# A change to a kernel

A Trainium2 kernel in Tile. Each change is traced through the code before it is run; then its result is given, and at the end why.

## The inputs

From the reference program:

~~~python
D_MODEL = 1024
BATCH = 1
SEQ = 1024
DEPTH = 1
A_HEADS = 8
A_HEAD_DIM = 64
A_WIDTH = A_HEADS * A_HEAD_DIM
IDX_HEADS = 8
IDX_DIM = 32
INDEX_TOPK = 256
SPARSE_Q_BLOCK = 64
N_BUCKETS = 32
MAX_DISTANCE = 128
B_HEADS = 4
B_KEY_DIM = 64
B_VAL_DIM = 128
B_KEY_WIDTH = B_HEADS * B_KEY_DIM
B_WIDTH = B_HEADS * B_VAL_DIM
GATE_RANK = 16
GATE_TEMP = 16.0
GLA_CHUNK = 64
MIX_WIDTH = A_WIDTH + B_WIDTH
PROJ_SPLITS = (A_WIDTH, A_WIDTH, A_WIDTH,
               IDX_HEADS * IDX_DIM, IDX_DIM, IDX_HEADS,
               B_KEY_WIDTH, B_KEY_WIDTH, B_WIDTH,
               GATE_RANK, B_WIDTH)
PROJ_WIDTH = 3 * A_WIDTH + IDX_HEADS * IDX_DIM + IDX_DIM + IDX_HEADS + 2 * B_KEY_WIDTH + B_WIDTH + GATE_RANK + B_WIDTH
N_GROUPS = 4
EXPERTS_PER_GROUP = 8
N_EXPERTS = N_GROUPS * EXPERTS_PER_GROUP
EXPERT_TOPK = 2
D_EXPERT = 256
EPS = 1e-6
kernel_name = "hymba_dsa_gla_hier_moe_layer"
_drawn_inputs = setup_inputs
def setup_inputs(seed: int = 0) -> dict:
    key = jax.random.key(seed)
    ks = jax.random.split(key, 20)
    f32 = jnp.float32
    nrm = lambda k, shape, scale: jax.random.normal(k, shape, f32) * scale
    return {
        "x": nrm(ks[0], (BATCH, SEQ, D_MODEL), 1.0),
        "norm1_g": 1.0 + nrm(ks[1], (DEPTH, D_MODEL), 0.01),
        "w_in": nrm(ks[2], (DEPTH, D_MODEL, PROJ_WIDTH), D_MODEL ** -0.5),
        "q_norm_g": 1.0 + nrm(ks[3], (DEPTH, A_HEAD_DIM), 0.01),
        "k_norm_g": 1.0 + nrm(ks[4], (DEPTH, A_HEAD_DIM), 0.01),
        "rel_bias": nrm(ks[5], (N_BUCKETS, A_HEADS), 0.5),
        "gla_gate_w2": nrm(ks[6], (DEPTH, GATE_RANK, B_KEY_WIDTH), GATE_RANK ** -0.5),
        "gla_gate_b": nrm(ks[7], (DEPTH, B_KEY_WIDTH), 0.1),
        "gla_out_norm_g": 1.0 + nrm(ks[8], (DEPTH, B_VAL_DIM), 0.01),
        "w_out": nrm(ks[9], (DEPTH, MIX_WIDTH, D_MODEL), MIX_WIDTH ** -0.5),
        "norm2_g": 1.0 + nrm(ks[10], (DEPTH, D_MODEL), 0.01),
        "w_router_group": nrm(ks[11], (DEPTH, D_MODEL, N_GROUPS), D_MODEL ** -0.5),
        "b_router_group": nrm(ks[12], (DEPTH, N_GROUPS), 0.01),
        "w_router_expert": nrm(ks[13], (DEPTH, D_MODEL, N_EXPERTS), D_MODEL ** -0.5),
        "b_router_expert": nrm(ks[14], (DEPTH, N_EXPERTS), 0.01),
        "w_exp_gate": nrm(ks[15], (DEPTH, N_EXPERTS, D_MODEL, D_EXPERT), D_MODEL ** -0.5),
        "w_exp_up": nrm(ks[16], (DEPTH, N_EXPERTS, D_MODEL, D_EXPERT), D_MODEL ** -0.5),
        "w_exp_down": nrm(ks[17], (DEPTH, N_EXPERTS, D_EXPERT, D_MODEL), D_EXPERT ** -0.5),
    }
def setup_inputs(seed=0):
    import zlib
    import numpy as np
    out = dict(_drawn_inputs(seed))
    spreads = {}
    factors = {'norm1_g': 2.768,
     'q_norm_g': 8.0,
     'k_norm_g': 8.0,
     'gla_out_norm_g': 4.208,
     'norm2_g': 3.089,
     'b_router_group': 4.868,
     'b_router_expert': 4.497}
    for name, (base, spread) in spreads.items():
        noise = np.random.default_rng([zlib.crc32(name.encode()), seed]).standard_normal(out[name].shape)
        drawn = base * np.exp(spread * noise) if base else spread * noise
        out[name] = __import__('jax').numpy.asarray(drawn.astype(out[name].dtype))
    for name, factor in factors.items():
        out[name] = (out[name] * factor).astype(out[name].dtype)
    return out
~~~

## The kernel

This version passes the check below. Parts that the changes do not touch are left out, as marked.

~~~python
from contextlib import ExitStack
from statistics import NormalDist
import numpy as np
import concourse.bass as bass
import concourse.tile as tile
from concourse import mybir
from concourse._compat import with_exitstack
F32 = mybir.dt.float32
F32R = mybir.dt.float32r
F16 = mybir.dt.float16
BF = mybir.dt.bfloat16
I32 = mybir.dt.int32
U8 = mybir.dt.uint8
AF = mybir.ActivationFunctionType
OP = mybir.AluOpType
AX = mybir.AxisListType
PSUM = bass.MemoryType.PSUM
DRAM = bass.MemoryType.DRAM
P = 128
S = 1024
D = 1024
NT = S // P
KC = D // P
EPS = 1e-6
QA, KA, VA, IQ, GLR, QB, KB, VB, RG = 0, 512, 1024, 1536, 2856, 1832, 2088, 2344, 2872
TOPK = 256
TARGET = 252.0
NSEARCH = 7
NROUND = 5
MASKE = ('GV', 'GV', 'GV', 'GV', 'GV', 'GV', 'GV', 'VV')
NEG = -1e30
MARK = -3e38
OUTSIDE = -2e38
MARK_T = -2.5e38
CAP = 96
NE = 32
WBUFS = 9
XBUFS = 2
MT = 1
H2 = 2
STEPS = (4, 9, 24, 46, 47)
SPLIT0 = 'GVGGGGGV'
HOLD = (0, 0, 1, 1, 2, 2, 2, 3)
AHEAD = (1, 4)
SLT = 4
RING = (4, 2)
LAG = 2
LAST = [(1, 29), (1, 30), (0, 31), (1, 31)]
DEEP = 4
MULT = ('VVVGGVVV', 'VVVVVVVV')
BY_VR = ('GVVVGVGV', 'GGVGGGGG')
BY_QKV = ('GGGGGGGG', 'GGGGGGGG')
THEN = ((0, 1), (-1,), (2,), ())
HELD = (12, 2, 3, 1)
FIRST = 2
AFTER = (3, 3, 4, 4, 4, 5, 5, 5, 6, 6, 7, 7)
GATE = (2, 2)
YLAST = 2
UNITS_U = 'VVVGVVVV'
UNITS_D = ' V V'
DELAY = 34
QK2 = 2
QKS = 1
QKE = 'VVGV'
SPLITO = 'GGGVGVGG'
OUTLAST = 6
RF = (0.8, 130)
SPLIT_AT = (0, 0, 0, 0, 0, 0, 0, 1)
OPAT = (0, 3)
SHARE = (None, (1, 1, 1, 1, 1, 1, 0.85, 1.3), (1, 1, 1, 1, 1, 1, 0.85, 1.3), (1, 1, 1, 1, 1, 1, 1, 1.3))
ROOM = (2.2, 2.8, 3.15, 3.3)
OROOM = (0, 0, 0, 6000, 6000, 6000, 6000, 6000, 0)
LOG_FLOOR = -21.0 * 16.0
LEVELS = (64, 32, 16, 8)
BUCKET_START = [0, 1, 2, 3, 4, 5, 6, 7, 8, 9, 10, 11, 12, 13, 14, 15, 16, 19, 21, 24, 27, 31, 35, 40, 46, 52, 59,
                67, 77, 87, 99, 113]
CF_ZQ = 0
CF_CS = CF_ZQ + 6
CF_TOK = CF_CS + 6
CF_IOTA8 = CF_TOK + NT
CF_FILL = CF_IOTA8 + 8
CF_STEP = CF_FILL + NT
CF_IDENT = CF_STEP + 4
CF_EPS = CF_IDENT + P
CF_N = CF_EPS + 2
CH_TRI = 0
CH_ONE = P
CH_IOTA = 2 * P
CH_N = CH_IOTA + NE
# ... lines 90 to 121 left out
def layer(ctx, tc, x, norm1_g, w_in, q_norm_g, k_norm_g, rel_bias, gla_gate_w2, gla_gate_b, gla_out_norm_g, w_out,
# ... lines 123 to 125 left out
    V, A, G, T = nc.vector, nc.scalar, nc.gpsimd, nc.tensor
    def f32(ap):
        return ap.bitcast(F32)
    A.preload_act_table_set("natural_log_exp_and_others")
    const = ctx.enter_context(tc.tile_pool(name="const", bufs=1, side="left"))
    p_psum = ExitStack()
    psum = p_psum.enter_context(tc.tile_pool(name="psum", bufs=2, space=PSUM))
    n_mm, n_tp = 3, 2
    dram = ctx.enter_context(tc.tile_pool(name="dram", bufs=1, space=DRAM))
    def ps_pj():
        return psum.tile([P, 512], F32, tag="pj", name="pj", bufs=2)
    def ps_tp():
        return psum.tile([P, 4, P], F32, tag="tp", name="tp", bufs=n_tp)
    def ps_mm():
        return psum.tile([P, 512], F32, tag="mm", name="mm", bufs=n_mm)
    def ps_po():
        return psum.tile([P, 512], F32, tag="po", name="po", bufs=1)
    def rsqrt(pool, y, ss, scale, bias, n, eng=None):
        e = eng or V
        u = pool.tile([P, n], F32, name="rs_u", tag=f"rs_u{n}")
        w = pool.tile([P, n], F32, name="rs_w", tag=f"rs_w{n}")
        A.activation(w, ss, AF.Ln, scale=scale, bias=eps[bias])
        A.activation(w, w, AF.Exp, scale=-0.5)
# ... lines 149 to 163 left out
    cf = const.tile([P, CF_N], F32, name="cf")
    nc.sync.dma_start(cf, con[:, :CF_N])
    ident = cf[:, CF_IDENT:CF_IDENT + P]
    eps = {EPS: cf[:, CF_EPS:CF_EPS + 1], 64 * EPS: cf[:, CF_EPS + 1:CF_EPS + 2]}
    ch = const.tile([P, CH_N], F16, name="ch")
    g1 = const.tile([P, KC], F32, name="g1")
    gs = const.tile([P, 5], F32, name="gs")
    gvo, gb, gqk, gk_ = gs[:, 0:1], gs[:, 1:3], gs[:, 3:4], gs[:, 4:5]
    rb = const.tile([32, 8], F32, name="rb")
    rstd = const.tile([P, NT], F32, name="rstd")
    nrstd = const.tile([P, NT], F32, name="nrstd")
    ssq = const.tile([P, NT], F32, name="ssq")
    h2d = dram.tile([S, D + NE], F32, name="h2d")
    skrow = dram.tile([8, 384], F32, name="skrow")
    skew = dram.tile([P, 8, 384], F32, name="skew")
    mixd = [dram.tile([P, KC, P], F32, name=f"mixd{t}") for t in range(NT)]
    rtp = ctx.enter_context(tc.tile_pool(name="rtp", bufs=1, side="left"))
    sel = rtp.tile([P, NT, NE], F16, name="sel")
    gates_k = rtp.tile([P, NT, NE], F32, name="gates_k")
    p_hold = ExitStack()
    hold = [p_hold.enter_context(tc.tile_pool(name=f"hold{i}", bufs=HOLD.count(i) * (i % 2 + 1), side="left"))
            for i in range(4)]
    def two_parts(t):
        pool = hold[HOLD[t]]
        if HOLD[t] % 2:
            return [pool.tile([P, D], F32R, name="w4", tag="w4") for _ in range(2)]
        w = pool.tile([P, 2, D], F32R, name="w8", tag="w8")
        return [w[:, 0], w[:, 1]]
    p_mask = ExitStack()
    mkp = p_mask.enter_context(tc.tile_pool(name="mkp", bufs=1, side="left"))
    gm = mkp.tile([P, 5, P], U8, name="gm")
    w2 = mkp.tile([16, 256], F32, name="w2")
    glr = mkp.tile([P, NT, 16], F32, name="glr")
    maskb = mkp.tile([P, NT * (NT + 1) // 2 * P], BF, name="maskb")
    def mask(t, a=0, b=None):
        o = t * (t + 1) // 2 * P
        return maskb[:, o + a:o + ((t + 1) * P if b is None else b)]
    p_h = ExitStack()
    wp = p_h.enter_context(tc.tile_pool(name="wp", bufs=WBUFS, side="right"))
    hT = []
    p2 = ExitStack()
    gqp = p2.enter_context(tc.tile_pool(name="gqp", bufs=10, side="right"))
    p1 = ExitStack()
    scp = p1.enter_context(tc.tile_pool(name="scp", bufs=1, side="left"))
    acc = {t: scp.tile([P, (t + 1) * P], F32, name=f"acc{t}") for t in range(2, NT)}
    p1b = ExitStack()
    idp = p1b.enter_context(tc.tile_pool(name="idp", bufs=2, side="left"))
    p1c = ExitStack()
    w1p = p1c.enter_context(tc.tile_pool(name="w1p", bufs=1, side="right"))
    def load_w(pieces, pool=None, width=384, by="GGGGGGGG"):
        wh, wl = [], []
        for kk in range(0, KC, 2):
            raw = wp.tile([P, 2, 384], F32, tag="wr", name="wr", bufs=3)[:, :, :width]
# ... lines 217 to 221 left out
            for k in range(2):
                a = (pool or wp).tile([P, width], F32R, tag=f"wh{kk + k}" if pool else "wh", name="wh")
                b = (pool or wp).tile([P, width], F32R, tag=f"wl{kk + k}" if pool else "wl", name="wl")
# ... lines 225 to 229 left out
    def project_steps(t, w, done, width=384):
        wh, wl = w
        ps = ps_pj()
        for k in range(KC):
            hh, hl = hT[t][0][:, k], hT[t][1][:, k]
            for i, (x_, y_) in enumerate(((hh, wh), (hh, wl), (hl, wh))):
                T.matmul(ps[:, :width], x_, y_[k], start=(k == 0 and i == 0), stop=(k == KC - 1 and i == 2))
                if k == KC - 1 and i == 2:
                    done(ps)
                yield width * 0.43
    def project(t, w, width=384):
        out_ = []
        for _ in project_steps(t, w, out_.append, width):
            pass
        return out_[0]
    def prepare(t):
        xt = idp.tile([P, D], F32, name="xt", tag="big", bufs=3)
        nc.sync.dma_start(xt, x[0, t * P:(t + 1) * P])
        hT.append([w.rearrange("p (k t) -> p k t", k=KC) for w in two_parts(t)])
        sq = idp.tile([P, D], BF, name="sq", tag="sq", bufs=1)
        for hf in range(2):
# ... lines 251 to 254 left out
            xs = idp.tile([P, 4, P], F32, name="xs", tag="xs")
# ... lines 256 to 259 left out
        A.activation(sq, xt, AF.Square, accum_out=ssq[:, c])
# ... lines 261 to 275 left out
    k4T = idp.tile([P, S], F32R, name="k4T", bufs=1)
    iww = idp.tile([P, NT, 8], F32, name="iww", bufs=1)
    q4Ts = {}
    prs = {}
    def index_evac(t, pj):
        pr = prs[t] = idp.tile([P, 312], F32, name="pr", tag="pr")
        A.activation(pr, pj[:, :312], AF.Copy, scale=rstd[:, t:t + 1])
        V.tensor_scalar(iww[:, t], pr[:, 288:296], 0.0625, None, op0=OP.mult)
    def index_operands(t):
        pr = prs[t]
        k4 = idp.tile([P, 2, 2, 32], F32R, name="k4", tag="k4")
# ... lines 287 to 295 left out
        q4 = idp.tile([P, 8, 2, 2, 32], F32R, name="q4", tag="q4", bufs=1)
# ... lines 297 to 301 left out
        q4T = idp.tile([P, 8, P], F32R, name="q4T", tag="q4T", bufs=3)
# ... lines 303 to 309 left out
    st = {n: scp.tile([P, 6], F32, name="st_" + n) for n in ("mean", "sd")}
    def score_sums(t):
        m = t * P
        j = slice(t - 2, t - 1)
        A.activation(mask(t, 0, m), acc[t][:, :m], AF.Copy, accum_out=st["mean"][:, j])
        G.tensor_scalar(st["mean"][:, j], st["mean"][:, j], 1.0 / m, None, op0=OP.mult)
        G.tensor_copy(mask(t, m), acc[t][:, m:])
        jk = idp.tile([P, D], BF, name="sq", tag="sq", bufs=1)
        A.activation(jk[:, :m], acc[t][:, :m], AF.Square, scale=m ** -0.5, accum_out=st["sd"][:, j])
    def score_steps(t):
        q4T = q4Ts[t]
        L = (t + 1) * P
        for h in range(8):
            rl = idp.tile([P, S], F32, name="rl", tag="big", bufs=3)
# ... lines 324 to 336 left out
    def qkv_load(p):
        c = p * P
        return load_w([(QB + c, P), (KB + c, P), (VB + 2 * c, P)], by=BY_QKV[p])
    def vr_load(p):
        c = p * P
        return load_w([(VB + 2 * c + P, P), (RG + 2 * c, 2 * P)], by=BY_VR[p])
    def evac_qkv(p, t, pj):
        gq[p, t] = gqp.tile([P, 384], F32, name="gq", tag="gq", bufs=9)
        A.activation(gq[p, t], pj[:, :384], AF.Copy, scale=rstd[:, t:t + 1])
    def evac_vr(p, t, pj):
        g = pools["gvp"].tile([P, 384], F32, name="gv", tag="gv", bufs=NT)
        gv[p, t] = g
        A.activation(g[:, :P], pj[:, :P], AF.Copy, scale=rstd[:, t:t + 1])
        e = g[:, P:]
        A.activation(e, pj[:, P:384], AF.Exp, scale=nrstd[:, t:t + 1])
        A.activation(e, e, AF.Ln, bias=1.0)
        A.activation(e, e, AF.Exp, scale=-1.0)
        V.scalar_tensor_tensor(e, pj[:, P:384], rstd[:, t:t + 1], e, op0=OP.mult, op1=OP.mult)
    def project_qkv(p, t, w):
        evac_qkv(p, t, project(t, w))
    def project_vr(p, t, w):
        evac_vr(p, t, project(t, w))
    for t in range(2, NT):
        prepare(t)
    craw = idp.tile([P, CH_N + 5 * P], F32, name="craw", tag="big", bufs=3)
# ... lines 362 to 367 left out
    def relative_bias():
        ps = ps_pj()
        T.matmul(ps[:8, :384], rb, bkt, start=True, stop=True)
        A.activation(sk, ps[:8, :384], AF.Copy, scale=-1.0)
        nc.sync.dma_start(skrow, sk)
        nc.sync.dma_start(skew, skrow[None].to_broadcast([P, 8, 384]))
    def filler():
# ... lines 375 to 381 left out
        pools["gvp"] = p2.enter_context(tc.tile_pool(name="gvp", bufs=1, side="right"))
# ... lines 383 to 415 left out
    glp = p2.enter_context(tc.tile_pool(name="glp", bufs=1, side="right"))
    srp = p1.enter_context(tc.tile_pool(name="srp", bufs=2, side="left"))
    st.update({n: srp.tile([P, 6], F32, name="st_" + n, bufs=1) for n in
               "v c lo hi clo chi num den w tmp".split()})
    gei = srp.tile([P, 6], I32, name="gei", bufs=1)
    lti = srp.tile([P, 6], I32, name="lti", bufs=1)
# ... lines 422 to 433 left out
    def search(it):
        for t in range(2, NT):
            j = t - 2
            jk = srp.tile([P, S], BF, name="jb", tag="jb")
# ... lines 438 to 467 left out
    nbad = const.tile([P, 1], F32, name="nbad")
    def search_end():
# ... lines 470 to 475 left out
        zero = srp.tile([P, P], F32, name="zero", tag="zero", bufs=1)
# ... lines 477 to 483 left out
    def make_mask(t):
        j = t - 2
        L = (t + 1) * P
        m8 = srp.tile([P, 8], F32, name="m8", tag="m8")
        k8 = srp.tile([P, 8], F32, name="k8", tag="k8")
        kp = srp.tile([P, 8], I32, name="kp", tag="kp")
        b1 = srp.tile([P, S], F32, name="b1", tag="jk")
# ... lines 491 to 497 left out
        b2 = srp.tile([P, S], F32, name="b2", tag="jk")
        V.match_replace(b2[:, :L], k8, b1[:, :L], MARK)
        V.tensor_scalar(mask(t), b2[:, :L], MARK_T, -NEG, op0=OP.is_gt, op1=OP.mult)
    st_s = [glp.tile([P, P], F32, name=f"st_s{p}") for p in range(2)]
    at = [glp.tile([P, 2, 2, P], F32, name=f"at{i}") for i in range(1)]
    for a in at:
        G.memset(a, 0.0)
    def halves(ap, h):
        v = ap.rearrange("p a t -> p (a t)").rearrange("p (n s) -> p n s", s=2 * h)
        return v[:, :, :h], v[:, :, h:]
    def by_head():
        return [ps_mm()[:, :2 * P].rearrange("p (i t) -> p i t", i=2) for _ in range(2)]
    stage, gla_out = {}, {}
    def run(g):
        for _ in g:
            pass
    def weave(main, fill):
        room = 0
        for ns in main:
            room += ns
            while room > 0:
                ns = next(fill, None)
                if ns is None:
                    room = 0
                    break
                room -= ns
    def gla1(p, u):
        ts = (2 * u, 2 * u + 1)
        tp = ps_tp()
        for i, t in enumerate(ts):
            T.transpose(tp[:, i], gq[p, t][:, 0:P], ident)
            T.transpose(tp[:, 2 + i], gq[p, t][:, P:2 * P], ident)
        qk = glp.tile([P, 4, P], F32, name="qk", tag="qk", bufs=2)
        A.activation(qk, tp, AF.Copy)
        qT, kTt = qk[:, 0:2], qk[:, 2:4]
        zp = ps_tp()
        for i, t in enumerate(ts):
            T.transpose(zp[:16, 2 + i], glr[:, t], ident)
        glT = glp.tile([16, 2, P], F32, name="glT", tag="glT")
        A.activation(glT, zp[:16, 2:4], AF.Copy)
        yield 700
        T.matmul(zp[:, 0:2].rearrange("p a t -> p (a t)"), w2[:, p * P:(p + 1) * P],
                 glT.rearrange("p a t -> p (a t)"), start=True, stop=True)
        zb = glp.tile([P, 2, P], F32, name="zb", tag="zb")
        l = glp.tile([P, 2, P], F32, name="l", tag="l")
        A.activation(zb, zp[:, 0:2], AF.Identity, bias=gb[:, p:p + 1])
        A.activation(l, zb, AF.Abs)
        A.activation(l, l, AF.Exp, scale=-1.0)
        A.activation(l, l, AF.Ln, bias=1.0)
# ... lines 547 to 549 left out
        b = glp.tile([P, 2, P], F32, name="b", tag="b")
        bc = glp.tile([P, 2, P], F32, name="bc", tag="bc")
# ... lines 552 to 554 left out
        dd = glp.tile([P, 6, 2, P], F32, name="dd", tag="dd", bufs=2)
        for i, h in enumerate(LEVELS):
            b0, b1 = halves(b, h)
            d0, d1 = halves(dd[:, i], h)
# ... lines 559 to 565 left out
        en = glp.tile([P, 2, P], F32, name="en", tag="en", bufs=2)
        A.activation(en, dd[:, 5], AF.Exp, scale=-0.0625)
        A.activation(dd, dd, AF.Exp, scale=0.0625)
        eb = glp.tile([P, 2, P], F32, name="eb", tag="eb", bufs=2)
        A.activation(eb, b, AF.Exp, scale=0.0625)
        el = glp.tile([P, 2], F32, name="el", tag="el", bufs=2)
        V.tensor_copy(el, eb[:, :, P - 1])
        on = [G if c == "G" else V for c in MULT[p]]
        for i, h in enumerate(LEVELS):
            e0, e1 = halves(dd[:, i], h)
            on[i].tensor_tensor(e0, halves(kTt, h)[0], e0, op=OP.mult)
            on[i].tensor_tensor(e1, halves(qT, h)[1], e1, op=OP.mult)
        kd, qd, qc, kc = dd[:, 4], eb, dd[:, 5], en
        on[4].tensor_tensor(kd, kTt, kd, op=OP.mult)
        on[5].tensor_tensor(qd, qT, qd, op=OP.mult)
        on[6].tensor_tensor(qc, qT, qc, op=OP.mult)
        on[7].tensor_tensor(kc, kTt, kc, op=OP.mult)
        stage[p, u] = dd, qd, qc, kc, kd, el
        yield 100
    def gla2(p, u):
        ts = (2 * u, 2 * u + 1)
        dd, qd, qc, kc, kd, el = stage.pop((p, u))
        a = at[0]
        rows = (slice(0, 64), slice(64, 128))
        for lv in range(5):
            pav = by_head()
            for i in range(2):
                for h in range(2):
                    if lv < 4:
                        n = LEVELS[lv]
                        T.matmul(pav[h][:, i, :64].rearrange("p (n s) -> p n s", s=n), dd[rows[h], lv, i],
                                 dd[rows[h], lv, i].rearrange("p (n s) -> p n s", s=2 * n)[:, :, n:],
                                 start=True, stop=True)
                    else:
                        T.matmul(pav[h][:, i], kc[rows[h], i], qc[rows[h], i], start=True, stop=True)
            for h in range(2):
                if lv < 4:
                    m = 64 // n
                    V.copy_predicated(
                        a[:, h].rearrange("p i (n s) -> p i n s", s=2 * n)[:, :, :, n:],
                        gm[:, lv].rearrange("p (n s) -> p n s", s=2 * n)[:, None, :, n:].to_broadcast([P, 2, m, n]),
                        pav[h][:, :, :64].rearrange("p i (n s) -> p i n s", s=n))
                else:
                    V.copy_predicated(a[:, h], gm[:, lv, None, :].to_broadcast([P, 2, P]), pav[h])
            yield 500
            if lv == 1 and p in gla_out:
                gla_out.pop(p)()
        tk = ps_tp()
        for i in range(2):
            T.transpose(tk[:, i], kd[:, i], ident)
        kt = glp.tile([P, 2, P], F32, name="kt", tag="kt")
        A.activation(kt, tk[:, 0:2], AF.Copy)
        yield 400
        po = by_head()
        s = st_s[p]
        for i, t in enumerate(ts):
            vals = (gq[p, t][:, 2 * P:], gv[p, t][:, :P])
            for h in range(2):
                T.matmul(po[h][:, i], a[:, h, i], vals[h], start=True, stop=(t == 0))
            for h in range(2):
                if t > 0:
                    T.matmul(po[h][:, i], qd[rows[h], i], s[rows[h]], start=False, stop=True)
            if t < NT - 1:
                pst = ps_tp()
                for h in range(2):
                    T.matmul(pst[rows[h], 0], kt[:, i, rows[h]], vals[h], start=True, stop=True)
                if t == 0:
                    V.tensor_copy(s, pst[:, 0])
# ... lines 634 to 636 left out
        ms = glp.tile([P, 4], F32, name="ms", tag="ms")
        sq = glp.tile([P, P], F32, name="gsq", tag="gsq")
        for i in range(2):
            for h in range(2):
                A.activation(sq, po[h][:, i], AF.Square, accum_out=ms[:, 2 * i + h:2 * i + h + 1])
        rsqrt(glp, ms, ms, 1.0 / P, 64 * EPS, 4)
        o = glp.tile([P, 4, P], F32, name="o", tag="qk", bufs=2).rearrange("p (i h) d -> p i h d", i=2)
        for i, t in enumerate(ts):
            for h in range(2):
                V.scalar_tensor_tensor(o[:, i, h], po[h][:, i], ms[:, 2 * i + h:2 * i + h + 1],
                                       gv[p, t][:, P + h * P:2 * P + h * P], op0=OP.mult, op1=OP.mult)
        def finish():
            tp = ps_tp()
            for i in range(2):
                for h in range(2):
                    T.transpose(tp[:, 2 * i + h], o[:, i, h], ident)
            oT = glp.tile([P, 4, P], F32, name="oT", tag="qk", bufs=2)
            A.activation(oT, tp, AF.Copy, scale=gvo)
            for i, t in enumerate(ts):
                nc.sync.dma_start(mixd[t][:, 4 + 2 * p:6 + 2 * p], oT[:, 2 * i:2 * i + 2])
        gla_out[p] = finish
    run(gla1(0, 0))
    search(0)
# ... lines 660 to 684 left out
    nb16 = const.tile([P, 1], F16, name="nb16")
# ... lines 686 to 688 left out
    flag = const.tile([1, 1], I32, name="flag")
    V.tensor_copy(flag, pf[0:1, 0:1])
    rv = nc.vector.value_load(flag[0:1, 0:1], min_val=0, max_val=6 * P)
    with tc.If(rv > 0):
        for t in range(2, NT):
            m8 = srp.tile([P, 8], F32, name="fm8", tag="m8")
# ... lines 695 to 700 left out
    ap1 = p_att.enter_context(tc.tile_pool(name="ap1", bufs=1, side="left"))
    kT = [ap1.tile([P, 2, S], F32R, name="kT0", tag="kT0"), None]
    va = [ap1.tile([P, NT, P], F32, name="va0", tag="va0"), None]
    bts = {}
    def load_bias(p, pool):
        bts[p] = pool.tile([P, 2, 256], F32, name="bt", tag="bt")
        for i in range(2):
            src = bass.AP(tensor=skew.tensor, offset=skew.offset + (2 * p + i) * 384 + 127,
                          ap=[[8 * 384 - 1, P], [1, 256]])
            nc.sync.dma_start(bts[p][:, i], src)
    def a_load(p):
        return load_w([(QA + p * P, P), (KA + p * P, P), (VA + p * P, P)])
    qparts, qk2s = {}, {}
    clock, due = [0], []
    def attention_norm(p, t, pj):
        qk = ap1.tile([P, 4, 64], F32, name="aqk", tag="aqk")
        A.activation(qk.rearrange("p h d -> p (h d)"), pj[:, :256], AF.Copy, scale=rstd[:, t:t + 1])
        A.activation(va[p % 2][:, t], pj[:, 256:384], AF.Copy, scale=rstd[:, t:t + 1])
        sq = ap1.tile([P, 4, 64], F32, name="asq", tag="asq")
        A.activation(sq, qk, AF.Square)
        sm = ap1.tile([P, 4], F32, name="asm", tag="asm")
        V.tensor_reduce(sm, sq, axis=AX.X, op=OP.add)
        rsqrt(ap1, sm, sm, 1.0 / 64, EPS, 4)
        qk2 = qk2s[p, t] = ap1.tile([P, 4, 2, 64], F32, name="qk2", tag="qk2", bufs=QK2)
# ... lines 725 to 727 left out
    def attention_operands(p, t):
        qk2 = qk2s.pop((p, t))
        tp = ps_tp()
        for h in range(4):
            T.transpose(tp[:, h], qk2[:, h].rearrange("p a d -> p (a d)"), ident)
        qp = ap1.tile([P, 2, 2, P], F32R, name="qp", tag="qp", bufs=8)
        qparts[p, t] = qp
        if QKS and p:
            qks = atp.tile([P, 4, P], F32, name="qks", tag="qks", bufs=QKS)
# ... lines 737 to 740 left out
            (A.copy if QKE[0] == "A" else eng[QKE[0]].tensor_copy)(qp[:, 0], qks[:, 0:2])
            (A.copy if QKE[1] == "A" else eng[QKE[1]].tensor_copy)(dst, qks[:, 2:4])
# ... lines 743 to 750 left out
    def attention_projections(p):
        w = a_load(p)
        for t in range(NT):
            if p == 3 and 0 < t <= OUTLAST + 1:
                split_out(t - 1, [wp.tile([P, 2, 384], F32, tag="wr", name="wr", bufs=3).rearrange(
                    "p k c -> p (k c)")[:, :512] for _ in range(2)])
            for ns in project_steps(t, w, lambda ps: attention_norm(p, t, ps)):
                yield ns
                clock[0] += 1
                if due and due[0] <= clock[0]:
                    due.pop(0)
                    attention_operands(*list(qk2s)[0])
                    yield 440
    def gla_fill(w):
        for t in range(4, NT):
            yield from project_steps(t, w, lambda ps: evac_vr(1, t, ps))
        load_bias(0, ap1)
        yield from attention_projections(0)
    def gla_main():
        for u in range(4):
            for ns in gla2(1, u):
                yield ns * ROOM[u]
            if u < 2:
                yield from gla1(1, u + 2)
# ... lines 775 to 778 left out
    run(fill)
    gla_out.pop(1)()
    p2.close()
    ap2 = p_att.enter_context(tc.tile_pool(name="ap2", bufs=1, side="left"))
    kT[1] = ap2.tile([P, 2, S], F32R, name="kT1")
    va[1] = ap2.tile([P, NT, P], F32, name="va1")
    atp = p_att.enter_context(tc.tile_pool(name="atp", bufs=2, side="left"))
    def scores(p, t, i, sums):
        L = (t + 1) * P
# ... lines 788 to 790 left out
        cb = atp.tile([P, 256], F32, name="cb", tag="cb")
        G.tensor_tensor(cb[:, :near], bts[p][:, i, 256 - near:], mask(t, far, L), op=OP.add)
        z = atp.tile([P, S], F32, name="z", tag="z", bufs=3)
        mx = atp.tile([P, 4], F32, name="mx", tag="mx", bufs=4)
        mn, j = 3e38, 0
        for c, n in key_chunks(t):
            ps = ps_mm()
            T.matmul(ps[:, :n], qp[:, 0, i], kT[p % 2][:, i, c:c + n], start=True, stop=False)
            T.matmul(ps[:, :n], qp[:, 1, i], kT[p % 2][:, i, c:c + n], start=False, stop=True)
            for a, b, add in ((c, min(c + n, far), mask(t)), (max(c, far), c + n, None)):
                if a < b:
                    add_ = mask(t, a, b) if add is not None else cb[:, a - far:b - far]
                    V.tensor_tensor_reduce(z[:, a:b], ps[:, a - c:b - c], add_, 1.0, mn, OP.add, OP.min,
                                           mx[:, j:j + 1])
                    mn, j = mx[:, j:j + 1], j + 1
        A.activation(z[:, :L], z[:, :L], AF.Exp, bias=mn, scale=-1.0, accum_out=sums[:, i:i + 1])
        return z
    def transpose_probs(t, z):
        pt = atp.tile([P, NT, P], F32, name="pt", tag="pt", bufs=3)
        for kb in range(0, t + 1, 4):
            n = min(4, t + 1 - kb)
            tp = ps_tp()
            for j in range(n):
                T.transpose(tp[:, j], z[:, (kb + j) * P:(kb + j + 1) * P], ident)
            if kb == 0:
                A.activation(pt[:, kb:kb + n], tp[:, :n], AF.Copy)
            else:
                V.tensor_copy(pt[:, kb:kb + n], tp[:, :n])
        return pt
    def values(p, t, pts, sums):
        po = ps_po()
        for kb in range(t + 1):
            for i in range(2):
                T.matmul(po[64 * i:64 * i + 64, :P], va[p % 2][:, kb, i * 64:i * 64 + 64], pts[i][:, kb],
                         start=(kb == 0), stop=(kb == t))
        T.transpose(po[:, P:2 * P], sums.rearrange("p i d -> p (i d)"), ident)
        by_row = atp.tile([P, P], F32, name="by_row", tag="by_row")
        A.activation(by_row, po[:, P:2 * P], AF.Copy)
        oa = atp.tile([P, P], F32, name="oa", tag="oa")
        V.tensor_tensor(oa, po[:, :P], by_row, op=OP.mult)
        nc.sync.dma_start(mixd[t][:, p], oa)
    def attend(sequence, before=None):
        for now in sequence + [None]:
            zs, pts = [], []
            if now:
                sums = atp.tile([P, 2], F32, name="sums", tag="sums")
            for i in range(2):
                if now:
                    zs.append(scores(*now, i, sums))
                    if i:
                        V.reciprocal(sums, sums)
                        wide = atp.tile([P, 2, 64], F32, name="wide", tag="wide")
# ... lines 843 to 853 left out
    def split_out(t, raw):
        for i, w in enumerate(two_parts(t)):
            k, c = t % 4 * 2 + i, t // 4
            nc.sync.dma_start(raw[i], w_out[0, k * P:(k + 1) * P, c * 512:c * 512 + 512])
            woh[k, c], wol[k, c] = w[:, :512], w[:, 512:]
            A.activation(woh[k, c], raw[i], AF.Copy)
            (G if SPLITO[t] == "G" else V).tensor_tensor(wol[k, c], raw[i], f32(woh[k, c]), op=OP.subtract)
# ... lines 861 to 882 left out
    mxp = p_mx.enter_context(tc.tile_pool(name="mxp", bufs=2, side="right"))
    g2b = mxp.tile([P, D], F32, name="g2b", bufs=1)
    g2 = mxp.tile([P, KC], F32, name="g2", bufs=1)
    wr = mxp.tile([P, KC, 36], F32, name="wr", bufs=1)
    rbias = mxp.tile([P, 36], F32, name="rbias", bufs=1)
# ... lines 888 to 895 left out
    tri, one = ch[:, CH_TRI:CH_TRI + P], ch[:, CH_ONE:CH_ONE + P]
    lacc = rtp.tile([P, 8, 4, 2, 3], F32, name="lacc")
    count = rtp.tile([P, NE], F16, name="count")
    pos = rtp.tile([P, NT, NE], F32, name="pos")
    ne = rtp.tile([P, NE], F32, name="ne")
    mine = rtp.tile([P, NE], I32, name="mine")
    idx = rtp.tile([P, NE], I32, name="idx")
    def positions(j, t):
        pl = ps_mm()
        T.matmul(pl[:, 64:64 + NE], tri, sel[:, t], start=True, stop=(j == 0))
        if j:
            T.matmul(pl[:, 64:64 + NE], one, count, start=False, stop=True)
        return pl
    def list_slots(j, t, pl, free):
        slot = mxp.tile([P, NE], F32, name="slot", tag="slot", bufs=1)
        V.scalar_tensor_tensor(slot, free, cf[:, CF_FILL + j:CF_FILL + j + 1], pl[:, 64:64 + NE], op0=OP.mult,
                               op1=OP.add)
        ge = mxp.tile([P, 4, NE], F16, name="lge", tag="lge", bufs=1)
        V.tensor_tensor(ge, slot[:, None, :].to_broadcast([P, 4, NE]),
                        cf[:, CF_STEP:CF_STEP + 4, None].to_broadcast([P, 4, NE]), op=OP.is_ge)
        low = mxp.tile([P, NE], F16, name="low", tag="low", bufs=1)
        V.scalar_tensor_tensor(slot, ge[:, 1], -32.0, slot, op0=OP.mult, op1=OP.add)
        V.scalar_tensor_tensor(slot, ge[:, 2], -32.0, slot, op0=OP.mult, op1=OP.add)
        V.tensor_scalar(low, slot, 1000.0, None, op0=OP.min)
        return ge, low
    def list_places(low):
        bb = mxp.tile([P, NE, 32], F16, name="bb", tag="bb", bufs=1)
        V.tensor_tensor(bb, low[:, :, None].to_broadcast([P, NE, 32]),
                        ch[:, None, CH_IOTA:CH_IOTA + 32].to_broadcast([P, NE, 32]), op=OP.is_equal)
        return bb
    def list_products(pl, bb, aa):
        plv = pl[:, 128:320].rearrange("p (b i s g) -> p b i s g", b=8, i=4, s=2)
        for b in range(8):
            T.matmul(plv[:, b], bb[:, 4 * b:4 * b + 4].rearrange("p e l -> p (e l)"),
                     aa[:, :, :, 4 * b:4 * b + 4].rearrange("p s g i -> p i s g"), start=True, stop=True)
        return plv
    def extend_count(j, t):
        if j:
            V.tensor_tensor(count, count, sel[:, t], op=OP.add)
        else:
            V.tensor_copy(count, sel[:, t])
    def extend_lists(j, t):
        pl = positions(j, t)
        extend_count(j, t)
        free = mxp.tile([P, NE], F32, name="free", tag="free", bufs=1)
        V.tensor_scalar(free, sel[:, t], -1.0, 1.0, op0=OP.mult, op1=OP.add)
        ge, low = list_slots(j, t, pl, free)
        V.tensor_copy(pos[:, t], pl[:, 64:64 + NE])
        bb = list_places(low)
        V.tensor_scalar(ge, ge, cf[:, CF_TOK + t:CF_TOK + t + 1], None, op0=OP.mult)
        aa = mxp.tile([P, 2, 3, NE], F16, name="aa", tag="aa", bufs=1)
# ... lines 947 to 956 left out
    def project_out(t):
        xt = xts[t] = mxp.tile([P, D], F32, name="xt2", tag="xt2", bufs=XBUFS)
        nc.sync.dma_start(xt, x[0, t * P:(t + 1) * P])
        mt = mxp.tile([P, KC, P], F32, name="mt", tag="mt", bufs=MT)
        mixed[t] = nc.sync.dma_start(mt, mixd[t])
        mhl = []
        for hf in range(2):
            m = mxp.tile([P, 2, 4, P], F32R, name="mhl", tag="mhl", bufs=2)
# ... lines 965 to 984 left out
    def transposed(x2, h2T, c, n):
        tp = ps_tp()
        for k in range(n):
            T.transpose(tp[:, k], x2[:, (c + k) * P:(c + k + 1) * P], ident)
        A.activation(h2T[:, c:c + n], tp[:, :n], AF.Copy)
    def router(pr, h2T, ks):
        for k in ks:
            T.matmul(pr[:, :36], h2T[:, k], wr[:, k], start=(k == 0), stop=(k == KC - 1))
    def route_tiles():
        h2T = mxp.tile([P, KC, P], F32, name="h2T", tag="h2T", bufs=1)
        h2 = mxp.tile([P, D + NE], F32, name="h2", tag="h2", bufs=H2)
        sm = mxp.tile([P, 16], F32, name="sm", tag="sm")
        lg = mxp.tile([P, 40], F32, name="lg", tag="lg")
        G.memset(lg[:, 4:8], OUTSIDE)
        return h2T, h2, sm, lg
    def select(t, pr, sm, lg):
        V.scalar_tensor_tensor(lg[:, 0:4], pr[:, 0:4], sm[:, 0:1], rbias[:, 0:4], op0=OP.mult, op1=OP.add)
        V.scalar_tensor_tensor(lg[:, 8:40], pr[:, 4:36], sm[:, 0:1], rbias[:, 4:36], op0=OP.mult, op1=OP.add)
        m8 = mxp.tile([P, 8], F32, name="gm8", tag="gm8")
        V.max(m8, lg[:, 0:8])
        V.memset(m8[:, 1:8], -MARK)
        mr = mxp.tile([P, 8], F32, name="mr", tag="mr")
        V.match_replace(mr, m8, lg[:, 0:8], MARK)
        V.tensor_scalar(mr, mr, MARK_T, NEG, op0=OP.is_gt, op1=OP.mult)
        em = mxp.tile([P, 4, 8], F32, name="em", tag="em")
# ... lines 1010 to 1012 left out
        k8 = mxp.tile([P, 8], F32, name="gk8", tag="gk8")
        V.max(k8, emf)
        V.memset(k8[:, 2:8], -MARK)
        mr2 = mxp.tile([P, NE], F32, name="mr2", tag="mr2")
# ... lines 1017 to 1019 left out
    def exponentials(m8, k8, emf, lg, sm):
        V.tensor_scalar(sm[:, 3:4], k8[:, 0:1], -1.0, None, op0=OP.mult)
        V.tensor_scalar(sm[:, 1:2], m8[:, 0:1], -1.0, None, op0=OP.mult)
        eg = mxp.tile([P, 4], F32, name="eg", tag="eg")
        ex = mxp.tile([P, NE], F32, name="ex", tag="ex")
        A.activation(ex, emf, AF.Exp, bias=sm[:, 3:4])
        A.activation(eg[:, 0:2], k8[:, 0:2], AF.Exp, bias=sm[:, 3:4], accum_out=sm[:, 4:5])
        A.activation(eg, lg[:, 0:4], AF.Exp, bias=sm[:, 1:2], accum_out=sm[:, 2:3])
        return ex
    def route(t):
# ... lines 1030 to 1047 left out
        nc.sync.dma_start(h2d[t * P:(t + 1) * P], h2)
    def then(stage):
        for n in THEN[stage]:
            if n < 0:
                nc.sync.dma_start(out[0, order[-1] * P:(order[-1] + 1) * P], xts[order[-1]])
            else:
                load_chunk(sum(HELD[:2]) + n)
    def finish_route(j, t):
# ... lines 1056 to 1068 left out
        junk = mxp.tile([P, D], F32, name="junk", tag="xt2", bufs=XBUFS)
# ... lines 1070 to 1072 left out
        w = mxp.tile([P, 1], F32, name="rs_wl", tag="rs_wl", bufs=1)
        u = mxp.tile([P, 1], F32, name="rs_ul", tag="rs_ul", bufs=1)
        A.activation(w, sm[:, 7:8], AF.Ln, scale=1.0 / D, bias=sm[:, 8:9])
        A.activation(w, w, AF.Exp, scale=-0.5)
# ... lines 1077 to 1088 left out
        free = mxp.tile([P, NE], F32, name="free", tag="free", bufs=1)
        V.tensor_scalar(free, sel[:, t], -1.0, 1.0, op0=OP.mult, op1=OP.add)
        by = mxp.tile([P, 2, NE], F16, name="by", tag="by", bufs=1)
# ... lines 1092 to 1098 left out
        aa = mxp.tile([P, 2, 3, NE], F16, name="aa", tag="aa", bufs=1)
        gd = mxp.tile([P, 3, NE], F16, name="gd", tag="gd", bufs=1)
# ... lines 1101 to 1128 left out
    def load(dst, src, size=1):
        ins = nc.sync.dma_start(dst, src)
        if len(loads) >= DEEP:
            tc.add_manual_dep(ins.ins, loads[-DEEP].ins.name, mybir.DependencyInfo(
                mybir.DependencyClass.Sync, mybir.DependencyReason.DATA), reason="in flight")
        loads.extend([ins] * size)
# ... lines 1135 to 1139 left out
    def load_chunk(n):
        if n >= len(chunks):
            return
        kind, e, h = chunks[n]
        w = raw[n] = ewps[held[n % len(held)]].tile([P, 2 * D], F32, name="w8", tag="w8")
        if kind:
            v, src = w.rearrange("p (c d) -> p c d", c=2), w_exp_down[0, e].rearrange("(p c) d -> p c d", c=2)
            for c in range(2):
                load(v[:, c], src[:, c])
        else:
            for i, u in enumerate((w_exp_gate, w_exp_up)):
                load(w[:, i * D:i * D + D], u[0, e, h * 512:h * 512 + 512].rearrange("(p k) f -> p (k f)", k=4))
    def routed():
        for j, t in enumerate(order[:-1]):
            yield from route(t)
            yield
            yield from extend_lists(j, t)
            yield
        yield from finish_route(NT - 1, order[-1])
    gdma = [None]
    side = routed()
    def finish():
        for j, t in enumerate(order):
            for n, _ in enumerate(project_out(t)):
                yield 216
                if n in STEPS and (j or n == STEPS[-1]):
                    next(side)
                    yield 500
    fill = finish()
    for j in range(NT + 1):
        room = 0
        n = slot[3 * NT + j]
        for t in range(OUTLAST + 1, NT):
            if SPLIT_AT[t] == j:
                raw_ = mxp.tile([P, D], F32, name="xt2", tag="xt2", bufs=XBUFS)
# ... lines 1175 to 1184 left out
    ewps.append(p7.enter_context(tc.tile_pool(name="ewp", bufs=HELD[0], side="left")))
    ewps.extend((hold[0], hold[2]))
    def split(pool, u, parts, engine):
        w = pool.tile([P, D], F32R, name="w4", tag="w4")
        hi, lo = w[:, :512], w[:, 512:]
        a, b = (hi, lo) if len(u.shape) == 2 else (v.rearrange("p (a f) -> p a f", a=2) for v in (hi, lo))
        A.activation(a, u, AF.Copy)
        (G if engine == "G" else V).tensor_tensor(b, u, f32(a), op=OP.subtract)
        parts.append((hi, lo))
    def pieces_up(w):
        v = w.rearrange("p (i k f) -> p k i f", i=2, k=4)
        return [v[:, k] for k in range(4)]
    def pieces_down(w):
        return [w[:, (c * 2 + n) * 512:][:, :512] for n in range(2) for c in range(2)]
    ups, downs, rings = {}, {}, []
    free_places = set()
    def done_with(n):
        if n >= FIRST:
            free_places.add(n)
        while min(free_places, default=-1) == next_free[0]:
            free_places.remove(next_free[0])
            load_chunk(next_free[0] + len(held))
            next_free[0] += 1
# ... lines 1208 to 1243 left out
    psum = p_psum.enter_context(tc.tile_pool(name="psum3", bufs=2, space=PSUM))
    n_mm, n_tp = 4, 2
    over = rtp.tile([1, 1], F32, name="over")
    V.tensor_reduce(over, ne[0:1], axis=AX.X, op=OP.max)
    overi = rtp.tile([1, 1], I32, name="overi")
# ... lines 1249 to 1251 left out
    ewps.append(p8.enter_context(tc.tile_pool(name="ewz", bufs=HELD[3], side="right")))
    exp_ = p8.enter_context(tc.tile_pool(name="exp", bufs=2, side="right"))
    def three(ps, x, y, first, last):
        T.matmul(ps, x[0], y[0], start=first, stop=False)
        T.matmul(ps, x[0], y[1], start=False, stop=False)
        T.matmul(ps, x[1], y[0], start=False, stop=last)
    def split_tokens(x, n):
        x["xT"] = exp_.tile([P, 2, KC, n], F32R, name="xT", tag="xT")
        for hf in range(2):
# ... lines 1261 to 1267 left out
            if hf and "e" in x:
                x["gate"] = exp_.tile([P, 1], F32, name="gate", tag="gate", bufs=3)[:n]
# ... lines 1270 to 1272 left out
    def up(x, n, parts, after=lambda: None):
        pu = ps_pj()
        for k in range(KC):
            three(pu[:n], (x["xT"][:, 0, k], x["xT"][:, 1, k]), parts[k], k == 0, k == KC - 1)
            after()
            if k == KC - 1:
                sl = x["sl"] = exp_.tile([P, 256], F32, name="sl", tag="sl", bufs=LAG + 1)
                A.activation(sl[:n], pu[:n, 0:256], AF.Silu)
                V.scalar_tensor_tensor(sl[:n], sl[:n], x["gate"], pu[:n, 256:512], op0=OP.mult, op1=OP.mult)
            yield
    def down(x, n, parts, store, after=lambda: None, done=lambda: None):
# ... lines 1284 to 1286 left out
        hT0 = exp_.tile([P, n], F32, name="hT0", tag="hT0")
        hTt = exp_.tile([P, 2, n], F32R, name="hTt", tag="hTt")
# ... lines 1289 to 1292 left out
        if x.get("e", 0) < NE - YLAST:
            y = exp_.tile([P, D], F32, name="y", tag="y", bufs=1)
        else:
            y = ewps[0].tile([P, 2 * D], F32, name="w8", tag="w8")[:, :D]
# ... lines 1297 to 1308 left out
    def fetch(e):
        xg = exp_.tile([P, D + NE], F32, name="xg", tag="xg", bufs=3)
        if e < 3:
            ins = G.indirect_dma_start(out=xg[:CAP], out_offset=None, in_=h2d[:],
                                       in_offset=bass.IndirectOffsetOnAxis(ap=idx[:CAP, e:e + 1], axis=0))
        else:
            ins = G.indirect_dma_start(out=xg[:CAP], out_offset=None, in_=h2d[:],
                                       in_offset=bass.IndirectOffsetOnAxis(ap=idxf[:CAP, e:e + 1], axis=0),
                                       bounds_check=S - 1, oob_is_err=False)
        return {"xg": xg, "e": e, "ins": ins}
    def store_to(e):
        def store(y):
            G.indirect_dma_start(out=out[0], out_offset=bass.IndirectOffsetOnAxis(ap=idx[:CAP, e:e + 1], axis=0),
                                 in_=y[:CAP], in_offset=None, compute_op=OP.add)
        return store
    idxf = exp_.tile([P, NE], I32, name="idxf", bufs=1)
    minef = exp_.tile([P, NE], F32, name="minef", bufs=1)
# ... lines 1326 to 1342 left out
    def step():
        next(unit, None)
# ... lines 1345 to 1368 left out
    wpool = p7.enter_context(tc.tile_pool(name="wpool", bufs=12, side="left"))
    exp_ = p7.enter_context(tc.tile_pool(name="exp_all", bufs=2, side="right"))
    nov = nc.values_load(overi[0:1, 0:1], min_val=0, max_val=S)
    god = dram.tile([NE, P, NT], F32, name="god")
    with tc.If(nov > CAP):
        gov = exp_.tile([P, NE, NT], F32, name="gov", bufs=1)
# ... lines 1375 to 1378 left out
        with tc.For_i(0, NE, 1) as e:
            wgu = exp_.tile([P, 2, 2 * D], F32, name="wgu", tag="wgu")
# ... lines 1381 to 1384 left out
            wd = exp_.tile([P, 2 * D], F32, name="wd", tag="wd")
# ... lines 1386 to 1392 left out
            ge = exp_.tile([P, NT], F32, name="ge", tag="ge")
            nc.sync.dma_start(ge, god[bass.ds(e, 1)].rearrange("o p t -> p (o t)"))
            for t in range(NT):
                x["xg"] = exp_.tile([P, D + NE], F32, name="xg", tag="xg", bufs=3)
                nc.sync.dma_start(x["xg"][:, :D], h2d[t * P:(t + 1) * P, :D])
                def store(y, t=t):
                    G.dma_start(out[0, t * P:(t + 1) * P], y, accum_op=OP.add)
# ... lines 1400 to 1405 left out
def key_chunks(t):
    L = (t + 1) * P
    if L <= 512:
        return [(0, L)]
    first = 384 if L in (640, 896) else 512
    return [(0, first), (first, L - first)]
_INS = ['x', 'norm1_g', 'w_in', 'q_norm_g', 'k_norm_g', 'rel_bias', 'gla_gate_w2', 'gla_gate_b', 'gla_out_norm_g',
        'w_out', 'norm2_g', 'w_router_group', 'b_router_group', 'w_router_expert', 'b_router_expert', 'w_exp_gate',
        'w_exp_up', 'w_exp_down']
def kernel(**inputs):
# ... lines 1416 to 1420 left out
    for name, a in named:
        arrays[f"in_{name}_dram"] = a
        args.append(nc.dram_tensor(f"in_{name}_dram", a.shape, mybir.dt.from_np(a.dtype), kind="ExternalInput").ap())
    args.append(nc.dram_tensor("out_0_dram", (1, S, D), F32, kind="ExternalOutput").ap())
# ... lines 1425 to 1429 left out
~~~

## The check

Each version is built for the chip and then run in the instruction-level simulator with its race detector on. The run must end, and the outputs must be finite and agree with the reference within bounds. A version can fail by a data race, a semaphore race, a deadlock, NaN or inf, wrong values, a read of memory that it has not written, or a refusal by the build. The simulator fills memory that was never written with NaN and refuses most reads of bytes that still belong to an earlier tile. Tile gives a tile its slot at its first write; tiles of one tag take their slots in the order in which the code first writes them, while other ready work may be reordered; a deadlock over slots is found when the kernel is built.

## Change 1, to the kernel above

~~~diff
--- before.py
+++ after.py
@@ -180,6 +180,7 @@
     rtp = ctx.enter_context(tc.tile_pool(name="rtp", bufs=1, side="left"))
     sel = rtp.tile([P, NT, NE], F16, name="sel")
     gates_k = rtp.tile([P, NT, NE], F32, name="gates_k")
+    pos = rtp.tile([P, NT, NE], F32, name="pos")
     p_hold = ExitStack()
     hold = [p_hold.enter_context(tc.tile_pool(name=f"hold{i}", bufs=HOLD.count(i) * (i % 2 + 1), side="left"))
             for i in range(4)]
@@ -507,7 +508,7 @@
         return v[:, :, :h], v[:, :, h:]
     def by_head():
         return [ps_mm()[:, :2 * P].rearrange("p (i t) -> p i t", i=2) for _ in range(2)]
-    stage, gla_out = {}, {}
+    stage, gla_out, glTs = {}, {}, {}
     def run(g):
         for _ in g:
             pass
@@ -531,11 +532,15 @@
         A.activation(qk, tp, AF.Copy)
         qT, kTt = qk[:, 0:2], qk[:, 2:4]
         zp = ps_tp()
-        for i, t in enumerate(ts):
-            T.transpose(zp[:16, 2 + i], glr[:, t], ident)
-        glT = glp.tile([16, 2, P], F32, name="glT", tag="glT")
-        A.activation(glT, zp[:16, 2:4], AF.Copy)
-        yield 700
+        if u < 2 or not p:
+            glT = (glp.tile([16, 2, P], F32, name="glT", tag="glT") if u < 2 else
+                   (gates_k, pos)[u - 2][:16].rearrange("p t e -> p (t e)").rearrange("p (a t) -> p a t", a=2))
+            for i, t in enumerate(ts):
+                T.transpose(zp[:16, 2 + i], glr[:, t], ident)
+            A.activation(glT, zp[:16, 2:4], AF.Copy)
+            glTs[u] = glT
+            yield 700
+        glT = glTs[u]
         T.matmul(zp[:, 0:2].rearrange("p a t -> p (a t)"), w2[:, p * P:(p + 1) * P],
                  glT.rearrange("p a t -> p (a t)"), start=True, stop=True)
         zb = glp.tile([P, 2, P], F32, name="zb", tag="zb")
@@ -610,13 +615,14 @@
             yield 500
             if lv == 1 and p in gla_out:
                 gla_out.pop(p)()
-        tk = ps_tp()
-        for i in range(2):
-            T.transpose(tk[:, i], kd[:, i], ident)
-        kt = glp.tile([P, 2, P], F32, name="kt", tag="kt")
-        A.activation(kt, tk[:, 0:2], AF.Copy)
-        yield 400
-        po = by_head()
+            if lv == 2:
+                tk = ps_tp()
+                for i in range(2):
+                    T.transpose(tk[:, i], kd[:, i], ident)
+                kt = glp.tile([P, 2, P], F32, name="kt", tag="kt")
+                A.activation(kt, tk[:, 0:2], AF.Copy)
+                yield 400
+        po = [ps[:, :2 * P].rearrange("p (i t) -> p i t", i=2) for ps in (ps_po(), ps_mm())]
         s = st_s[p]
         for i, t in enumerate(ts):
             vals = (gq[p, t][:, 2 * P:], gv[p, t][:, :P])
@@ -767,6 +773,7 @@
         load_bias(0, ap1)
         yield from attention_projections(0)
     def gla_main():
+        yield 4000
         for u in range(4):
             for ns in gla2(1, u):
                 yield ns * ROOM[u]
@@ -896,7 +903,6 @@
     tri, one = ch[:, CH_TRI:CH_TRI + P], ch[:, CH_ONE:CH_ONE + P]
     lacc = rtp.tile([P, 8, 4, 2, 3], F32, name="lacc")
     count = rtp.tile([P, NE], F16, name="count")
-    pos = rtp.tile([P, NT, NE], F32, name="pos")
     ne = rtp.tile([P, NE], F32, name="ne")
     mine = rtp.tile([P, NE], I32, name="mine")
     idx = rtp.tile([P, NE], I32, name="idx")
~~~

### Trace

1. The hunks in order.
- Hunk 1: `pos` (`[P, NT, NE]` F32, pool `rtp`, bufs=1) is declared right after `gates_k`.
- Hunk 2: a new dict `glTs`.
- Hunk 3, `gla1`: the `glr` transposes into `zp[:16, 2 + i]` and the copy to `glT` run only under `u < 2 or not p`. For u = 2, 3, `glT` is a view of partitions 0-15 of `gates_k` or `pos`, kept in `glTs[u]`. Touches PSUM tag `tp`, tag `glT`, `gates_k`, `pos`.
- Hunk 4, `gla2`: the `kd` transposes and the `kt` copy move inside the level loop at `lv == 2`. `po` comes from `ps_po()` and `ps_mm()` instead of two `mm` tiles. Touches tags `tp` (2 slots), `kt` (1), `po` (1), `mm` (3).
- Hunk 5: `yield 4000` at the head of `gla_main`.
- Hunk 6: the old declaration of `pos` goes.

2. Shape and legality of the views. `gates_k[:16]` is `[16, 8, 32]`, 256 fp32 per partition. Regrouped with a=2 it is `[16, 2, 128]`, the shape of `glT` and of `zp[:16, 2:4]`. The partitions come from dim 0 and start at 0. The Trainium skill, page "SBUF — State Buffer", states that later dims step along the same partition; here they span 256 elements, exactly one row. ScalarE writes fp32 SBUF from PSUM. The matmul takes lhsT `w2[:, p*128:(p+1)*128]` `[16, 128]` and rhs `[16, 256]`, both on partitions 0-15, and writes 256 columns into one bank.

3. Who writes `glTs[u]` before it is read?
- (0,0), (0,1): fresh `glT` tile, written, then read by the matmul of the same call.
- (0,2): writes `gates_k[:16]`; (0,3): writes `pos[:16]`.
- (1,0), (1,1): `u < 2` holds, so a fresh tile is written again and `glTs[u]` is replaced. No released tile is reread.
- (1,2), (1,3): the block is skipped and `glTs[2]`, `glTs[3]` are read.

`gla_main` issues `gla1(1, u + 2)` after `gla2(1, u)`. `gla2(1, 0)` pops `stage[1, 0]`. The p = 0 calls after `run(gla1(0, 0))` are in lines 660-684, left out. `gla_main` loops over p = 1 only, and no printed line after it runs p = 0, which points to all p = 0 work being issued earlier. The cached value is the transpose of `glr[:, t]` for `ts = (2u, 2u+1)`, which does not depend on p; into `zb`, p enters through `w2` and `gb` only.

4. Is the cache overwritten between (0,2) and (1,2)? The printed writer of `pos` is `V.tensor_copy(pos[:, t], pl[:, 64:64 + NE])` in `extend_lists`, which runs in the routing phase, after `gla_out.pop(1)()` and `p2.close()`. It is the same tile object, so Tile tracks the write after the matmul's read. `gates_k` has no printed writer before routing. Its writers are in route and finish_route, partly left out.

5. Do leftovers reach the router? Partitions 0-15 of both tiles now hold finite `glr` values instead of NaN. `pos[:, t]` is overwritten on all 128 partitions. A read of unwritten bytes in the passing version would have been refused or carried NaN, so on the paths that ran every byte read later is written first under its own name, and those writes are unchanged.

6. Space. `rtp` holds the same tiles: `pos`, 8 × 32 × 4 = 1024 bytes per partition, only changes its place in the declaration order. Each tile has its own tag with one slot, so an earlier first write takes nothing from another tile. PSUM: pj 2 + tp 2 + mm 3 + po 1 = 8 banks, with `po` already counted for `values`.

7. `zp` on the skipped path. Its first write is now the matmul into `zp[:, 0:2]` with `start=True`; the only printed read is `A.activation(zb, zp[:, 0:2], ...)`. `zp[:16, 2:4]` is read only inside the skipped block. The `tp` order in `gla1` is `tp`, then `zp`, two slots. The waits removed are those on `glr` and on the `glT` slot; the matmul now waits on the old write of the view, which is long ordered before it.

8. Tag `tp` in `gla2`. Order per call: `finish`'s `tp` at lv 1, `tk` at lv 2, then `pst` for i = 0 and i = 1. `tk` needs the slot two tiles back. Its reader is an earlier ScalarE copy or state update, issued before. `tk` itself is freed by the `kt` copy directly after. `kd = dd[:, 4]` is complete in `gla1`, and levels 0-3 read `dd[.., lv, ..]`, level 4 reads `kc`, `qc`; nothing in the loop writes `dd[:, 4]`. The inner `for i in range(2)` rebinds `i`, which each level resets. Fill work woven in at `yield 400` may take `tp` in `attention_operands`; those tiles are freed by readers issued in the same call.

9. Tag `kt`, one slot. The new `kt` write waits on the previous call's `pst` matmuls, all issued before this call began. For u = 3: t = 6 reads `kt[:, 0]`, t = 7 skips `pst`. `kt` stays live over levels 3 and 4, and no other `kt` tile is made in between.

10. Tags `po` and `mm`. `po[0]` is in the `po` bank, `po[1]` in an `mm` bank: two live tiles, two banks. Per h and i: `start=True` writes `po[h][:, i]`, then the `start=False` matmul adds. The Trainium skill, page "PSUM — Partial Sum Buffer", states that a first matmul clears the bits of its whole bank but not the data. Group i = 0 ends before i = 1 starts, so columns 0-127 keep their sum. The adds come from row tiles 0-63 (h = 0) and 64-127 (h = 1), and go to different banks, which meets the page's warning on row tiles. `pav` still takes two `mm` tiles per level; at lv 0 of the next call one is the third slot, the other waits on readers already issued. The `po` slot is released by the `o` products at the end of the call. `values` first uses tag `po` in `attend`, after `p2.close()`. Other users of `ps_po` in left-out lines (686-688 define `pf`) are not visible.

11. `yield 4000`. `weave` advances `fill` by 4000 ns of budget before `gla2(1, 0)`. At 384 × 0.43 = 165 per step that is 25 steps: the 24 matmuls of t = 4 with `evac_vr(1, 4)`, and one of t = 5. Does `gv[1, 4]` wait for a slot? Tag `gv` has 8 slots; `gv[1, 4]` reuses the slot of an earlier tile, four or more back from `gv[1, 0]`, hence a p = 0 tile whose readers in `gla2(0, ·)` precede `gla_main`. With more lead, `gv[1, t]` exists earlier than `gla2(1, t // 2)` needs it. The two dropped `yield 700` cost 1400, less than the 4000 gained. Fill may reach further into `attention_projections(0)`: `qp` has 8 slots for 8 tiles, `QKS and p` is false for p = 0, so `atp` is not touched, and `a_load(0)` takes `wh`, `wl` slots whose readers are the projections issued just before.

12. Weighing. No printed line gives a race, an unwritten read or a slot cycle. The riskiest new access is the read of `gates_k[:16]` and `pos[:16]` in `gla1(1, 2)` and `gla1(1, 3)`. It is closed by `A.activation(glT, zp[:16, 2:4], AF.Copy)` in the p = 0 call on the same tile, with the router's writes issued later. The residual risk is a slot cycle or tight space in left-out lines. The forecast is a pass.

Verdict before the run: it passes the check (chance of passing: 80 in 100).

### Result

The version passed the check. It also gave the right result on a Trainium2 chip.

## Why change 1 passed

A near version failed with a data race:

~~~text
PsumBankConflict: PSUM bank conflict (core 0): PE WRITE(po_2095) and the earlier PE WRITE(po_2095) both use PSUM bank 7, partitions 0-31, and nothing orders them: the earlier instruction is PE instruction #895 and engine PE is only synchronized with PE instructions through #886. PSUM collision: two Tensor Engine matmuls from different row tiles (stationary operands at SBUF partitions 0 and 64, tiling mode 64x128) write the same PSUM bank quadrant (partitions 0-127 and 0-127) without ordering. The PE array runs different row tiles of one tiling mode concurrently; on trn2 this is NRT error 1004 (PSUM_COLLISION) at 4 or more fp32 columns per matmul and silently wrong sums at 1-2 columns.
[cut]
~~~

From that version to this one:

~~~diff
--- before.py
+++ after.py
@@ -623,14 +623,13 @@
                 A.activation(kt, tk[:, 0:2], AF.Copy)
                 yield 400
-        po = ps_po().rearrange("p (h i t) -> p h i t", h=2, i=2)
-        po = [po[:, 0], po[:, 1]]
+        po = [ps[:, :2 * P].rearrange("p (i t) -> p i t", i=2) for ps in (ps_po(), ps_mm())]
         s = st_s[p]
         for i, t in enumerate(ts):
             vals = (gq[p, t][:, 2 * P:], gv[p, t][:, :P])
             for h in range(2):
-                T.matmul(po[h][:, i], a[:, h, i], vals[h], start=(i == 0 and h == 0), stop=False)
+                T.matmul(po[h][:, i], a[:, h, i], vals[h], start=True, stop=(t == 0))
             for h in range(2):
                 if t > 0:
-                    T.matmul(po[h][:, i], qd[rows[h], i], s[rows[h]], start=False, stop=(i == 1 and h == 1))
+                    T.matmul(po[h][:, i], qd[rows[h], i], s[rows[h]], start=False, stop=True)
             if t < NT - 1:
                 pst = ps_tp()
~~~

The most fragile place is `po` in `gla2`. The state term `T.matmul(po[h][:, i], qd[rows[h], i], s[rows[h]], start=False, stop=True)` contracts over 64 partitions: 0-63 for h = 0, 64-127 for h = 1. These are two row tiles, issued back to back, each writing 128 columns on all 128 partitions. The Trainium skill, page "PSUM — Partial Sum Buffer", gives the rule: different row tiles may not write one bank at once, and software must separate them.

The line `po = [ps[:, :2 * P]... for ps in (ps_po(), ps_mm())]` gives each head its own live tile and so its own bank, as `by_head()` did with two `mm` tiles before the change.

The near version packed both heads into one tile: `ps_po().rearrange("p (h i t) -> p h i t", h=2, i=2)`, 2 × 2 × 128 = 512 fp32, one bank. Its message names two PE writes to `po_2095` in bank 7, stationary operands at partitions 0 and 64, mode 64x128. Of the printed matmuls into a `po` tile, only the `qd` pair fits: its stationary `qd[rows[h], i]` starts at those partitions and spans 64 of them. The message puts four or more columns at error 1004 on trn2; no chip run of the near version is shown.

With a bank per head, `start=True` for i = 1 clears bits only after group i = 0 has ended, and the data stays.

The trace in hindsight. One clause of step 10 was off: it counted the `mm` slots at lv 0 of the next call as if `po` still held two of them. Now `po[1]` holds one, so by the printed lines both new `pav` tiles can take the two slots of level 4, whose `copy_predicated` readers are already issued; the conclusion stands. Step 10 decided it: it put the h = 0 and h = 1 adds, from row tiles 0-63 and 64-127, in different banks. Step 12 ranked the cached `gates_k[:16]` and `pos[:16]` reads as riskiest; the near version's fault lay at `po`. Steps 3, 4 and 5 rested on left-out lines: the order of the p = 0 calls and the router's writers. Step 11 assumed the `weave` call and the order of `gv` tiles; its 25 steps recount (4000 / 165.12 = 24.2). The pass settles the doubts on slot cycles and space, and the cached views for the paths that ran.

To carry over. When a change moves or merges PSUM outputs, check the start partitions of each matmul's stationary operand: matmuls from different row tiles of one tiling mode, such as 0-63 and 64-127, that would write the same PSUM bank quadrant need separate PSUM tiles or an ordering between them, since queue order on TensorE does not keep them apart in one bank.
